# A change to a kernel

A Trainium2 kernel in Tile for eight cores. Each change is traced through the code before it is run; then its result is given, and at the end why.

## The inputs

From the reference program:

~~~python
D_MODEL = 1024
BATCH = 1
SEQ = 512
DEPTH = 1
N_ATTN_HEADS = 8
ATTN_HEAD_DIM = 64
ATTN_WIDTH = N_ATTN_HEADS * ATTN_HEAD_DIM
Q_BLOCK = 128
FORGET_BIAS_OFFSET = 3.0
N_SGU_GROUPS = 8
SGU_GROUP_DIM = 64
SGU_WIDTH = N_SGU_GROUPS * SGU_GROUP_DIM
CHUNK = 128
N_BRANCHES = 2
D_FF = 2816
RMS_EPS = 1e-6
LN_EPS = 1e-5
IN_SIZES = (ATTN_WIDTH, ATTN_WIDTH, ATTN_WIDTH, N_ATTN_HEADS, SGU_WIDTH, SGU_WIDTH, N_BRANCHES * D_MODEL)
IN_WIDTH = sum(IN_SIZES)
SPLIT_POINTS = tuple(sum(IN_SIZES[:i + 1]) for i in range(len(IN_SIZES) - 1))
kernel_name = "macaron_fox_sgu_gated_hybrid"
_drawn_inputs = setup_float32
def setup_float32(seed: int = 0) -> dict:
    key = jax.random.key(0)
    ks = jax.random.split(key, 20)
    f32 = jnp.float32
    def nrm(k, shape, scale):
        return jax.random.normal(k, shape, f32) * scale
    L = DEPTH
    return {
        "x": nrm(ks[0], (BATCH, SEQ, D_MODEL), 1.0),
        "ffn1_norm": 1.0 + nrm(ks[1], (L, D_MODEL), 0.05),
        "ffn1_w_in": nrm(ks[2], (L, D_MODEL, 2 * D_FF), D_MODEL ** -0.5),
        "ffn1_w_out": nrm(ks[3], (L, D_FF, D_MODEL), D_FF ** -0.5),
        "mix_norm": 1.0 + nrm(ks[4], (L, D_MODEL), 0.05),
        "w_in": nrm(ks[5], (L, D_MODEL, IN_WIDTH), D_MODEL ** -0.5),
        "b_forget": FORGET_BIAS_OFFSET + nrm(ks[6], (L, N_ATTN_HEADS), 0.1),
        "b_gate": nrm(ks[7], (L, N_BRANCHES * D_MODEL), 0.1),
        "sgu_ln_gain": 1.0 + nrm(ks[8], (L, SGU_WIDTH), 0.05),
        "sgu_ln_bias": nrm(ks[9], (L, SGU_WIDTH), 0.05),
        "sgu_w_spatial": nrm(ks[10], (L, N_SGU_GROUPS, CHUNK, CHUNK), CHUNK ** -0.5),
        "sgu_b_spatial": 1.0 + nrm(ks[11], (L, N_SGU_GROUPS, CHUNK), 0.1),
        "w_up_attn": nrm(ks[12], (L, ATTN_WIDTH, D_MODEL), ATTN_WIDTH ** -0.5),
        "w_up_sgu": nrm(ks[13], (L, SGU_WIDTH, D_MODEL), SGU_WIDTH ** -0.5),
        "w_out": nrm(ks[14], (L, D_MODEL, D_MODEL), D_MODEL ** -0.5),
        "ffn2_norm": 1.0 + nrm(ks[15], (L, D_MODEL), 0.05),
        "ffn2_w_in": nrm(ks[16], (L, D_MODEL, 2 * D_FF), D_MODEL ** -0.5),
        "ffn2_w_out": nrm(ks[17], (L, D_FF, D_MODEL), D_FF ** -0.5),
        "final_norm": 1.0 + nrm(ks[18], (D_MODEL,), 0.05),
    }
def setup_float32(seed=0):
    import zlib
    import numpy as np
    out = dict(_drawn_inputs(seed))
    spreads = {}
    factors = {'b_forget': 53.872,
     'b_gate': 3.461,
     'sgu_ln_gain': 5.337,
     'sgu_ln_bias': 5.196,
     'ffn2_norm': 3.132}
    for name, (base, spread) in spreads.items():
        noise = np.random.default_rng([zlib.crc32(name.encode()), seed]).standard_normal(out[name].shape)
        drawn = base * np.exp(spread * noise) if base else spread * noise
        out[name] = __import__('jax').numpy.asarray(drawn.astype(out[name].dtype))
    for name, factor in factors.items():
        out[name] = (out[name] * factor).astype(out[name].dtype)
    return out
def setup_inputs():
    return {k: jnp.asarray(v).astype(jnp.bfloat16) for k, v in setup_float32(0).items()}
~~~

## The kernel

This version passes the check below.

~~~python
from concourse import mybir
import concourse.bass as bass
from concourse.masks import make_identity
AX = ("core_a", "core_b", "hbm")
F32 = mybir.dt.float32
BF = mybir.dt.bfloat16
ACT = mybir.ActivationFunctionType
OP = mybir.AluOpType
AXX = mybir.AxisListType.X
G = [list(range(8))]
WJ = [128, 128, 96]
HID = 352
def input_shard_spec():
    return {
        "ffn1_w_out": (None, AX, None),
        "ffn2_w_out": (None, AX, None),
        "sgu_w_spatial": (None, AX, None, None),
        "sgu_b_spatial": (None, AX, None),
        "sgu_ln_gain": (None, AX),
        "sgu_ln_bias": (None, AX),
        "b_forget": (None, AX),
        "mix_norm": (None, AX),
        "ffn2_norm": (None, AX),
        "final_norm": (AX,),
    }
def kernel(tc, ins, outs):
    nc = tc.nc
    out = outs[0][0]
    V, S, P, T, SP = nc.vector, nc.scalar, nc.gpsimd, nc.tensor, nc.sync
    pid = nc.sync.partition_id()
    ET = mybir.EngineType
    from contextlib import ExitStack
    with ExitStack() as es:
        cst = es.enter_context(tc.sbuf_pool(name="cst", bufs=1))
        wk = es.enter_context(tc.sbuf_pool(name="wk", bufs=2))
        ps = es.enter_context(tc.psum_pool(name="ps", bufs=8))
        es.enter_context(tc.manual_schedule(engines={ET.PE, ET.Activation, ET.DVE, ET.SP, ET.Pool}))
        def bank(dtype=F32, n=512):
            return ps.tile([128, n], dtype, name="bank", tag="bank")
        def dep(inst, name):
            tc.add_manual_dep(inst.ins, name, mybir.DependencyInfo(
                mybir.DependencyClass.Sync, mybir.DependencyReason.DATA), reason="load order")
        x = ins["x"][0]
        X0 = cst.tile([128, 8192], BF, name="X0", tag="X0")
        xr = []
        w1 = cst.tile([128, 8, 2, HID], BF, name="w1", tag="wi")
        def win_view(w):
            return w.rearrange("(k p) (two n) -> p k two n", p=128, two=2)
        w1v, w2v = win_view(ins["ffn1_w_in"][0]), win_view(ins["ffn2_w_in"][0])
        for t in range(4):
            xt = X0[:, t * 1024:(t + 1) * 1024]
            (S if t < 2 else SP).dma_start(out=xt, in_=x[t * 128:(t + 1) * 128, :])
            xr.append(xt)
            for k in ((), (0, 1), (2,), (3, 4, 5, 6, 7))[t]:
                SP.dma_start(out=w1[:, k], in_=w1v[:, k, :, bass.ds(pid * HID, HID)])
        warm = cst.tile([128, 512], BF, name="warm")
        V.memset(warm[:], 0.0)
        vec1 = cst.tile([8, 128], BF, name="vec1")
        S.dma_start(out=vec1[:], in_=ins["ffn1_norm"][0].rearrange("(k p) -> k p", p=128))
        def load_wout(nm, w):
            tt = cst.tile([128, 3, 1024], BF, name=nm, tag="wo")
            i_ = SP.dma_start(out=tt[:, 0:2, :], in_=w[0:256, :].rearrange("(j p) n -> p j n", p=128))
            SP.dma_start(out=tt[0:96, 2, :], in_=w[256:352, :])
            return tt, i_
        w1o, _ = load_wout("w1o", ins["ffn1_w_out"][0])
        xo = cst.tile([128, 4, 128], BF, name="xo")
        SP.dma_start(out=xo[:], in_=x.rearrange("(t p) n -> p t n", p=128)[:, :, bass.ds(pid * 128, 128)])
        own4 = cst.tile([4, 128], BF, name="own4")
        SP.dma_start(out=own4[0:2, :], in_=ins["b_gate"][0].rearrange("(two n) -> two n", two=2)[:, bass.ds(pid * 128, 128)])
        wsp = cst.tile([128, 128], BF, name="wsp")
        rows1 = cst.tile([1, 320], BF, name="rows1")
        def small_loads():
            P.dma_start(out=own4[2:3, :], in_=ins["mix_norm"][:, :])
            P.dma_start(out=own4[3:4, :], in_=ins["ffn2_norm"][:, :])
            P.dma_start(out=wsp[:], in_=ins["sgu_w_spatial"][0, 0])
            P.dma_start(out=rows1[:, 0:128], in_=ins["sgu_b_spatial"][0])
            P.dma_start(out=rows1[:, 128:192], in_=ins["sgu_ln_gain"][0].unsqueeze(0))
            P.dma_start(out=rows1[:, 192:256], in_=ins["sgu_ln_bias"][0].unsqueeze(0))
            P.dma_start(out=rows1[:, 256:257], in_=ins["b_forget"][0].unsqueeze(0))
        win = ins["w_in"][0].rearrange("(k p) n -> p k n", p=128)
        wvf = cst.tile([128, 8, 194], BF, name="wvf")
        wqk = cst.tile([128, 8, 128], BF, name="wqk")
        wga = cst.tile([128, 8, 128], BF, name="wga")
        wgs = cst.tile([128, 8, 128], BF, name="wgs")
        wup = cst.tile([128, 8, 128], BF, name="wup")
        wout = cst.tile([128, 8, 128], BF, name="wout")
        g4b = cst.tile([128, 128], BF, name="g4b")
        SP.dma_start(out=wvf[:, :, 0:64], in_=win[:, :, bass.ds(pid * 64 + 1024, 64)])
        SP.dma_start(out=wvf[:, :, 64:128], in_=win[:, :, bass.ds(pid * 64 + 2056, 64)])
        SP.dma_start(out=wvf[:, :, 128:192], in_=win[:, :, bass.ds(pid * 64 + 1544, 64)])
        SP.dma_start(out=wvf[:, :, 192:193], in_=win[:, :, bass.ds(pid + 1536, 1)])
        SP.dma_start(out=wqk[:, :, 0:64], in_=win[:, :, bass.ds(pid * 64, 64)])
        SP.dma_start(out=wqk[:, :, 64:128], in_=win[:, :, bass.ds(pid * 64 + 512, 64)])
        late = []
        def late_load(f):
            late.append(f)
        def up_load(hh):
            v_ = ins[("w_up_attn", "w_up_sgu")[hh]][0].rearrange("(r p) n -> p r n", p=64)
            return SP.dma_start(out=wup[hh * 64:hh * 64 + 64], in_=v_[:, :, bass.ds(pid * 128, 128)])
        w2ov = ins["ffn2_w_out"][0]
        up_load(0)
        up_load(1)
        SP.dma_start(out=wout[:], in_=ins["w_out"][0].rearrange("(r p) n -> p r n", p=128)[:, :, bass.ds(pid * 128, 128)])
        SP.dma_start(out=wga[:], in_=win[:, :, bass.ds(pid * 128 + 2568, 128)])
        late_load(lambda: [SP.dma_start(out=wgs[:], in_=win[:, :, bass.ds(pid * 128 + 3592, 128)])])
        for k in range(0, 8, 2):
            late_load(lambda k=k: [SP.dma_start(out=w2[:, k_], in_=w2v[:, k_, :, bass.ds(pid * HID, HID)])
                                   for k_ in (k, k + 1)])
        late_load(lambda: [SP.dma_start(out=w2o[:, 0:2, :], in_=w2ov[0:256, :].rearrange("(j p) n -> p j n", p=128))])
        late_load(lambda: [SP.dma_start(out=w2o[0:96, 2, :], in_=w2ov[256:352, :]),
                           SP.dma_start(out=g4b[:], in_=ins["final_norm"][:].partition_broadcast(128))])
        mark = [None]
        def load_after(n=1, name=None):
            name = name or mark[0]
            for i in range(n):
                if late:
                    for inst in late.pop(0)():
                        dep(inst, name)
        ident = cst.tile([128, 128], BF, name="ident")
        make_identity(nc, ident[:])
        identf = cst.tile([128, 128], F32, name="identf")
        P.tensor_copy(identf[:], ident[:])
        onesf = cst.tile([128, 128], F32, name="onesf")
        P.memset(onesf[:], 1.0)
        mhalf = cst.tile([128, 4], F32, name="mhalf")
        P.memset(mhalf[:], -0.5)
        halfI = cst.tile([128, 128], BF, name="halfI")
        quarI = cst.tile([128, 128], BF, name="quarI")
        onem = cst.tile([128, 1], BF, name="onem")
        negf = cst.tile([128, 128], F32, name="negf")
        one1 = cst.tile([1, 1], F32, name="one1")
        oneb = cst.tile([1, 128], BF, name="oneb")
        onec = cst.tile([128, 1], BF, name="onec")
        eps6 = cst.tile([128, 1], F32, name="eps6")
        tri = cst.tile([128, 128], F32, name="tri")
        cmask = cst.tile([128, 128], BF, name="cmask")
        wspm = cst.tile([128, 128], BF, name="wspm")
        P.memset(one1[:], 1.0)
        small_loads()
        def constants():
            P.tensor_scalar(halfI[:], ident[:], 0.5, None, OP.mult)
            P.tensor_scalar(quarI[:], ident[:], 0.25, None, OP.mult)
            P.memset(onem[:], 1.0 / 1024)
            P.memset(negf[:], -1.0)
            P.memset(oneb[:], 1.0)
            P.memset(onec[:], 1.0)
            P.memset(eps6[:], 1e-6)
            P.memset(tri[:], 1.0)
            P.affine_select(out=tri[:], in_=tri[:], compare_op=OP.is_ge, fill=0.0, base=0,
                            pattern=[[1, 128]], channel_multiplier=-1)
            P.memset(cmask[:], 0.0)
            P.affine_select(out=cmask[:], in_=cmask[:], compare_op=OP.is_ge, fill=1e30, base=0,
                            pattern=[[-1, 128]], channel_multiplier=1)
            P.affine_select(out=wspm[:], in_=wsp[:], compare_op=OP.is_ge, fill=0.0, base=0,
                            pattern=[[-1, 128]], channel_multiplier=1)
        junk = cst.tile([1, 8], F32, name="junk")
        def table(func):
            S.activation(junk[:, 0:1], one1[:], func)
        def new(nm, shape, dt=F32):
            return cst.tile(shape, dt, name=nm)
        H2 = range(2)
        rcv1 = [new(f"rcv1{h}", [128, 8, 256], BF) for h in H2]
        hg1a = [new(f"hg1a{h}", [128, 8, 256], BF) for h in H2]
        st1a = [new(f"st1a{h}", [128, 8, 2]) for h in H2]
        lsa = [new(f"lsa{h}", [128, 8, 4]) for h in H2]
        ra = [new(f"ra{h}", [128, 8, 256], BF) for h in H2]
        mga = [new(f"mga{h}", [128, 8, 256], BF) for h in H2]
        hg2a = [new(f"hg2a{h}", [128, 8, 256], BF) for h in H2]
        st2a = [new(f"st2a{h}", [128, 8, 2]) for h in H2]
        rcv2 = [new(f"rcv2{t}", [128, 8, 128], BF) for t in range(4)]
        fin = [new(f"fin{t}", [128, 8, 65]) for t in range(4)]
        cc = es.enter_context(tc.collective(
            replica_groups=G, sems=26,
            shared_outs=[b[:] for b in rcv1 + hg1a + st1a + lsa + mga + hg2a + st2a + rcv2 + fin]
            + [ra[h][q * 64:q * 64 + 64] for h in H2 for q in range(2)]))
        sems = list(cc.sems)
        def send(dst, y, gather):
            i0 = len(nc.cur_bb.bb.instructions)
            sem = sems.pop(0)
            if gather:
                inc = cc.remote_dma_broadcast_einops(dst, y, remote_sem=sem, repeat="R p f -> S p R f")
            else:
                inc = cc.remote_dma_broadcast_einops(dst, y, remote_sem=sem, rearrange="R p S f -> S p R f")
            cc.wait_inc(sem, inc, acquire=[dst])
            return nc.cur_bb.bb.instructions[i0].name
        table(ACT.Silu)
        pw = bank()
        for _ in range(6):
            T.matmul(pw[:], lhsT=warm[:, 0:128], rhs=warm[:], start=True, stop=True)
        xg = X0[:, 4096:8192].rearrange("p (k r) -> p k r", k=8)
        ss = cst.tile([128, 4], F32, name="ss")
        pv_ = bank(BF, 1024)
        T.transpose(pv_[:, 0:8], vec1[:], ident[0:8, 0:8])
        g1 = cst.tile([128, 8], F32, name="g1")
        V.tensor_copy(g1[:], pv_[:, 0:8])
        def sq_act(t):
            jk = wk.tile([128, 1024], BF, name="jk", tag="tg")
            S.activation(jk[:], xr[t], ACT.Square, accum_out=ss[:, t:t + 1])
        def sq_dve(t):
            jk3 = wk.tile([128, 1024], BF, name="jk3", tag="sb")
            V.tensor_tensor_reduce(jk3[:], xr[t], xr[t], 1.0, 0.0, OP.mult, OP.add, ss[:, t:t + 1])
        def turn_x0(h, pts, t):
            for k in range(8):
                o = (k % 4) * 256 + t * 128
                T.transpose(pts[k // 4][:, o:o + 128], xr[2 * h + t][:, k * 128:(k + 1) * 128], ident[:])
        def turn_x1(h, pts):
            for k in range(8):
                src = pts[k // 4][:, (k % 4) * 256:(k % 4 + 1) * 256]
                dst = xg[:, k, h * 256:(h + 1) * 256]
                if k % 2 == 0:
                    V.tensor_scalar(dst, src, g1[:, k:k + 1], None, OP.mult)
                else:
                    S.activation(dst, src, ACT.Copy, scale=g1[:, k:k + 1])
        def rows_rstd(nm, h, mean):
            if nm == "1":
                rq = new(f"rq{nm}{h}", [128, 2])
                V.tensor_scalar(rq[:], mean, 1.0 / 1024, 1e-6, OP.mult, OP.add)
                mean = rq[:]
            rr = new(f"rr{nm}{h}", [128, 2])
            P.tensor_tensor(rr[:], mean, mhalf[:, 0:2], OP.pow)
            return rr
        def diag(rr):
            dgs = []
            for t in range(2):
                dg = wk.tile([128, 128], F32, name="dg", bufs=4)
                V.tensor_scalar(dg[:], identf[:], rr[:, t:t + 1], None, OP.mult)
                dgs.append(dg)
            return dgs
        def spread(nm, h, dgs):
            pb = bank()
            for t in range(2):
                T.matmul(pb[:, t * 128:(t + 1) * 128], lhsT=onesf[:], rhs=dgs[t][:], start=True, stop=True)
            rs = new(f"rs{nm}{h}", [128, 256])
            V.tensor_copy(rs[:], pb[:, 0:256])
            return rs
        def evac(nm, h, j, pg, pu, rs, tanh):
            w = WJ[j]
            t1 = wk.tile([128, 256], F32, name="t1")
            V.tensor_tensor(t1[0:w], pg[0:w], rs[0:w], OP.mult)
            s1 = wk.tile([128, 256], BF, name="s1")
            if tanh:
                S.activation(s1[0:w], t1[0:w], ACT.Tanh, scale=0.5)
            else:
                S.activation(s1[0:w], t1[0:w], ACT.Silu)
            t2 = wk.tile([128, 256], BF, name="t2")
            V.tensor_tensor(t2[0:w], pu[0:w], rs[0:w], OP.mult)
            hd = new(f"{nm}h{h}{j}", [128, 256], BF)
            if tanh:
                t3 = wk.tile([128, 256], BF, name="t3")
                V.tensor_tensor(t3[0:w], t1[0:w], t2[0:w], OP.mult)
                V.scalar_tensor_tensor(hd[0:w], s1[0:w], 1.0, t3[0:w], OP.add, OP.mult)
            else:
                V.tensor_tensor(hd[0:w], s1[0:w], t2[0:w], OP.mult)
            return hd
        def in_g(p, w, j, g, rhs):
            for k in range(8):
                i_ = T.matmul(p[0:WJ[j], g * 256:(g + 1) * 256], lhsT=w[:, k, g, j * 128:j * 128 + WJ[j]],
                              rhs=rhs(k), start=k == 0, stop=k == 7)
                if g == 0 and k == 4:
                    mark[0] = i_.ins.name
        def in_j(w, j, rhs):
            p = bank()
            for g in range(2):
                in_g(p, w, j, g, rhs)
            return p[:, 0:256], p[:, 256:512]
        def out1(h, hid, dst, cts):
            for c in cts:
                po = bank()
                for kk in range(2):
                    k = 2 * c + kk
                    for j in range(3):
                        w = WJ[j]
                        mark[0] = T.matmul(po[:, kk * 256:(kk + 1) * 256], lhsT=w1o[0:w, j, k * 128:(k + 1) * 128],
                                           rhs=hid[j][0:w, :], start=j == 0, stop=j == 2).ins.name
                src = po[:].rearrange("p (s r) -> p s r", s=2)
                if c % 2 == 0:
                    V.tensor_copy(dst[:, 2 * c:2 * c + 2, :], src)
                else:
                    S.copy(dst[:, 2 * c:2 * c + 2, :], src)
        def squared(hT):
            sq = wk.tile([128, 256], BF, name="sq")
            S.activation(sq[:], hT, ACT.Square)
            return sq
        def stat_send(h, sq, dst, nm):
            pst = bank()
            for t in range(2):
                T.matmul(pst[:, t:t + 1], lhsT=sq[:, t * 128:(t + 1) * 128], rhs=onem[:], start=True, stop=True)
            st = new(f"st{nm}{h}", [128, 2])
            V.tensor_scalar(st[:], pst[:, 0:2], 1e-6 / 8, None, OP.add)
            mark[0] = send(dst, st[:], True)
        def summed(nm, h, src):
            sm = new(f"sm{nm}{h}", [128, src.shape[2]])
            V.tensor_reduce(sm[:], src.rearrange("p r f -> p f r"), AXX, OP.add)
            return sm
        nbf = cst.tile([128, 1], F32, name="nbf")
        own = cst.tile([128, 4], F32, name="own")
        hbg = cst.tile([128, 4], F32, name="hbg")
        g2, g3 = own[:, 2:3], own[:, 3:4]
        hg3 = hbg[:, 3:4]
        lngb = cst.tile([128, 64], F32, name="lngb")
        wsT = cst.tile([128, 128], BF, name="wsT")
        wsum = cst.tile([1, 128], F32, name="wsum")
        lbf = cst.tile([1, 64], F32, name="lbf")
        Bc = cst.tile([128, 64], F32, name="Bc")
        xoT = cst.tile([128, 512], BF, name="xoT")
        def prep0():
            pb = bank()
            T.matmul(pb[:, 0:4], lhsT=own4[:], rhs=ident[0:4, 0:4], start=True, stop=True)
            T.matmul(pb[:, 4:5], lhsT=oneb[:], rhs=rows1[:, 256:257], start=True, stop=True)
            T.matmul(pb[:, 64:128], lhsT=oneb[:], rhs=rows1[:, 128:192], start=True, stop=True)
            V.tensor_copy(own[:], pb[:, 0:4])
            V.tensor_scalar(nbf[:], pb[:, 4:5], -1.0, None, OP.mult)
            V.tensor_scalar(hbg[:], own[:], 0.5, None, OP.mult)
            V.tensor_copy(lngb[:], pb[:, 64:128])
            pt = bank(BF, 1024)
            for t in range(4):
                T.transpose(pt[:, t * 128:(t + 1) * 128], xo[:, t, :], ident[:])
            T.transpose(pt[:, 512:640], wspm[:], ident[:])
            S.copy(wsT[:], pt[:, 512:640])
            S.copy(xoT[:], pt[:, 0:512])
            V.tensor_copy(lbf[:], rows1[:, 192:256])
        def prep1():
            pws = bank()
            T.matmul(pws[0:1, 0:128], lhsT=onec[:], rhs=wsT[:], start=True, stop=True)
            V.tensor_copy(wsum[:], pws[0:1, 0:128])
        def prep2():
            pB = bank()
            T.matmul(pB[:, 0:64], lhsT=wsum[:], rhs=lbf[:], start=True, stop=False)
            T.matmul(pB[:, 0:64], lhsT=rows1[:, 0:128], rhs=oneb[:, 0:64], start=False, stop=True)
            S.copy(Bc[:], pB[:, 0:64])
        pts0 = [bank(BF, 1024) for _ in range(2)]
        turn_x0(0, pts0, 0)
        turn_x0(0, pts0, 1)
        turn_x1(0, pts0)
        sq_act(0)
        sq_dve(1)
        rr1 = [rows_rstd("1", 0, ss[:, 0:2]), None]
        constants()
        rs1 = [None, None]
        accA = [(bank(), bank()) for _ in range(3)]
        for k in range(8):
            for j in range(3):
                for g in range(2):
                    T.matmul(accA[j][g][0:WJ[j], 0:256], lhsT=w1[:, k, g, j * 128:j * 128 + WJ[j]],
                             rhs=xg[:, k, 0:256], start=k == 0, stop=k == 7)
            if k == 2:
                pts1 = [bank(BF, 1024) for _ in range(2)]
                turn_x0(1, pts1, 0)
                dg0 = diag(rr1[0])
            if k == 4:
                turn_x0(1, pts1, 1)
                turn_x1(1, pts1)
            if k == 6:
                rs1[0] = spread("1", 0, dg0)
        hid1 = [[], []]
        for j in range(3):
            hid1[0].append(evac("f1", 0, j, accA[j][0][:, 0:256], accA[j][1][:, 0:256], rs1[0], False))
        xB = lambda k: xg[:, k, 256:512]
        pB0 = in_j(w1, 0, xB)
        sq_act(2)
        sq_dve(3)
        rr1[1] = rows_rstd("1", 1, ss[:, 2:4])
        prep0()
        pB1 = bank()
        in_g(pB1, w1, 1, 0, xB)
        y1 = [new(f"y1{h}", [128, 8, 256], BF) for h in H2]
        out1(0, hid1[0], y1[0], (0, 1))
        dg1 = diag(rr1[1])
        out1(0, hid1[0], y1[0], (2, 3))
        send(rcv1[0][:], y1[0][:], False)
        in_g(pB1, w1, 1, 1, xB)
        pB1 = (pB1[:, 0:256], pB1[:, 256:512])
        rs1[1] = spread("1", 1, dg1)
        prep1()
        hid1[1].append(evac("f1", 1, 0, *pB0, rs1[1], False))
        hid1[1].append(evac("f1", 1, 1, *pB1, rs1[1], False))
        pB2 = in_j(w1, 2, xB)
        w2 = cst.tile([128, 8, 2, HID], BF, name="w2", tag="wi")
        load_after(2)
        prep2()
        hid1[1].append(evac("f1", 1, 2, *pB2, rs1[1], False))
        st = [dict(aT=new(f"aT{h}", [128, 256], BF)) for h in H2]
        def red1(h):
            pr = bank()
            T.matmul(pr[:, 0:256], lhsT=ident[:], rhs=xoT[:, h * 256:(h + 1) * 256], start=True, stop=False)
            for q in range(8):
                mark[0] = T.matmul(pr[:, 0:256], lhsT=halfI[:], rhs=rcv1[h][:, q, :], start=False, stop=q == 7).ins.name
            hg = new(f"hg1{h}", [128, 256], BF)
            V.tensor_scalar(hg[:], pr[:, 0:256], g2, None, OP.mult)
            send(hg1a[h][:], hg[:], True)
            st[h]["pr"] = pr
        def red1h(h):
            h1 = st[h]["h1"] = new(f"h1{h}", [128, 256])
            V.tensor_copy(h1[:], st[h]["pr"][:, 0:256])
        def red1s(h):
            st[h]["sq"] = squared(st[h]["pr"][:, 0:256])
        def red1b(h):
            stat_send(h, st[h]["sq"], st1a[h][:], "1")
        kT = new("kT", [64, 512], BF)
        cbs = new("cbs", [128, 512])
        vr = new("vr", [128, 4, 64], BF)
        sp = new("sp", [128, 4])
        def proj_rows(h, ts=(0, 1), ks=range(8)):
            d = st[h]
            if 0 in ts and 0 in ks:
                d["prow"] = bank()
            p = d["prow"]
            for t in ts:
                for k in ks:
                    mark[0] = T.matmul(p[:, t * 256:t * 256 + 193], lhsT=hg1a[h][:, k, t * 128:(t + 1) * 128],
                                       rhs=wvf[:, k, 0:193], start=k == 0, stop=k == 7).ins.name
        def proj_cols(h):
            d = st[h]
            d["pqk"] = p = bank()
            for k in range(8):
                T.matmul(p[:, 0:256], lhsT=wqk[:, k, :], rhs=hg1a[h][:, k, :], start=k == 0, stop=k == 7)
        def proj_gate(h, gi):
            d = st[h]
            if gi == 0:
                d["pg"] = bank()
                d["th"] = new(f"th{h}", [128, 2, 256])
            for k in range(8):
                i_ = T.matmul(d["pg"][:, gi * 256:(gi + 1) * 256], lhsT=(wga, wgs)[gi][:, k, :], rhs=hg1a[h][:, k, :],
                              start=k == 0, stop=k == 7)
                if k == 2:
                    mark[0] = i_.ins.name
        def gate_pre(h, gi):
            d = st[h]
            tg = d["tg"] = wk.tile([128, 256], F32, name="tg2", bufs=4)
            d["tg%d" % gi] = tg
            V.tensor_tensor(tg[:], d["pg"][:, gi * 256:(gi + 1) * 256], d["rs"][:], OP.mult)
        def gate_act(h, gi):
            d = st[h]
            S.activation(d["th"][:, gi, :], d["tg%d" % gi][:], ACT.Tanh, bias=hbg[:, gi:gi + 1], scale=0.5)
        def rstd2(h):
            d = st[h]
            d["rr"] = rows_rstd("2", h, summed("2", h, st1a[h][:])[:])
        def diag2(h):
            st[h]["dgs"] = diag(st[h]["rr"])
        def mix_ft(h):
            d = st[h]
            rr, p = d["rr"], d["prow"].rearrange("p (t c) -> p t c", t=2)
            ft = new(f"ft{h}", [128, 2])
            V.scalar_tensor_tensor(ft[:], p[:, :, 192], -1.0, rr[:], OP.mult, OP.mult)
            S.activation(sp[:, 2 * h:2 * h + 2], ft[:], ACT.Softplus, bias=nbf[:])
        def mix_g(h):
            d = st[h]
            rr, p = d["rr"], d["prow"].rearrange("p (t c) -> p t c", t=2)
            gv = d["gv"] = new(f"gv{h}", [128, 2, 64])
            lst = new(f"lst{h}", [128, 4])
            for t in range(2):
                S.activation(gv[:, t, :], p[:, t, 64:128], ACT.Gelu, scale=rr[:, t:t + 1], accum_out=lst[:, t:t + 1])
            gu = d["gu"] = new(f"gu{h}", [128, 2, 64])
            for t in range(2):
                S.activation(gu[:, t, :], p[:, t, 128:192], ACT.Gelu, scale=rr[:, t:t + 1])
            jv = wk.tile([128, 64], F32, name="jv")
            for t in range(2):
                V.tensor_tensor_reduce(jv[:], gv[:, t, :], gv[:, t, :], 1.0 / 512, 1e-5 / 8, OP.mult, OP.add, lst[:, 2 + t:3 + t])
            mix_u(h)
            send(lsa[h][:], lst[:], True)
        def mix_u(h):
            d = st[h]
            gu = d["gu"]
            d["lgu"] = lgu = new(f"lgu{h}", [128, 2, 64])
            d["bgu"] = bgu = new(f"bgu{h}", [128, 2, 64])
            P.tensor_tensor(lgu[:], gu[:], lngb[:].unsqueeze(1).to_broadcast([128, 2, 64]), OP.mult)
            P.tensor_tensor(bgu[:], gu[:], Bc[:].unsqueeze(1).to_broadcast([128, 2, 64]), OP.mult)
        def mix_spread(h):
            d = st[h]
            d["rs"] = spread("2", h, d["dgs"])
        def mix_v(h):
            d = st[h]
            p = d["prow"].rearrange("p (t c) -> p t c", t=2)
            V.tensor_tensor(vr[:, 2 * h:2 * h + 2, :], p[:, :, 0:64], d["rr"][:].unsqueeze(2).to_broadcast([128, 2, 64]), OP.mult)
        def mix_qk(h):
            d = st[h]
            rs = d["rs"]
            qT = d["qT"] = new(f"qT{h}", [64, 256], BF)
            V.scalar_tensor_tensor(qT[:], d["pqk"][0:64, 0:256], -0.125, rs[0:64], OP.mult, OP.mult)
            V.tensor_tensor(kT[:, h * 256:(h + 1) * 256], d["pqk"][64:128, 0:256], rs[64:128], OP.mult)
        def forget(h):
            d = st[h]
            gm = new(f"gm{h}", [128, 256])
            if h == 0:
                V.tensor_scalar(gm[:, 0:128], tri[:], sp[:, 0:1], None, OP.mult)
                V.tensor_scalar(gm[:, 128:256], tri[:], sp[:, 1:2], sp[:, 0:1], OP.mult, OP.add)
                pre = d["pre"] = new("pre", [128, 2])
                V.tensor_tensor(pre[:, 0:1], sp[:, 0:1], sp[:, 1:2], OP.add)
            else:
                pre = st[0]["pre"]
                V.tensor_tensor(pre[:, 1:2], pre[:, 0:1], sp[:, 2:3], OP.add)
                for t in range(2):
                    V.tensor_scalar(gm[:, t * 128:(t + 1) * 128], tri[:], sp[:, 2 + t:3 + t], pre[:, t:t + 1], OP.mult, OP.add)
            d["gm"] = gm
        def forget1(h):
            gm = st[h]["gm"]
            pcb = bank()
            for t in range(2):
                T.matmul(pcb[:, t * 128:(t + 1) * 128], lhsT=negf[:], rhs=gm[:, t * 128:(t + 1) * 128],
                         start=True, stop=True)
            st[h]["pcb"] = pcb
        def forget2(h):
            dst, src = cbs[:, h * 256:(h + 1) * 256], st[h]["pcb"][:, 0:256]
            if h == 0:
                V.tensor_copy(dst, src)
            else:
                S.copy(dst, src)
        def attend0(h):
            d = st[h]
            d["pS"] = {}
            for tt in (1, 0):
                t = 2 * h + tt
                w = (t + 1) * 128
                pS = bank()
                T.matmul(pS[:, 0:w], lhsT=d["qT"][:, tt * 128:(tt + 1) * 128], rhs=kT[:, 0:w], start=True, stop=False)
                T.matmul(pS[:, t * 128:w], lhsT=ident[:], rhs=cmask[:], start=False, stop=True)
                d["pS"][tt] = pS
        def soft(h, tt):
            d = st[h]
            w = (2 * h + tt + 1) * 128
            sb = wk.tile([128, 512], F32, name="sb")
            nm = wk.tile([128, 1], F32, name="nm", bufs=4)
            V.tensor_tensor_reduce(sb[:, 0:w], d["pS"][tt][:, 0:w], cbs[:, 0:w], 1.0, 3e38, OP.add, OP.min, nm[:])
            pe = wk.tile([128, 512], BF, name="pe")
            sm = wk.tile([128, 1], F32, name="sm", bufs=4)
            S.activation(pe[:, 0:w], sb[:, 0:w], ACT.Exp, bias=nm[:], scale=-1.0, accum_out=sm[:])
            d["e%d" % tt] = (pe, sm)
        def norm(h, tt):
            d = st[h]
            w = (2 * h + tt + 1) * 128
            pe, sm = d["e%d" % tt]
            rm = wk.tile([128, 1], F32, name="rm", bufs=4)
            V.reciprocal(rm[:], sm[:])
            pn = d["pn%d" % tt] = wk.tile([128, 512], BF, name="pn")
            V.tensor_scalar(pn[:, 0:w], pe[:, 0:w], rm[:], None, OP.mult)
        def turn(h, tt):
            d = st[h]
            pn = d["pn%d" % tt]
            pt = bank(BF, 1024)
            t = 2 * h + tt
            for k in range(t + 1):
                T.transpose(pt[:, k * 128:(k + 1) * 128], pn[:, k * 128:(k + 1) * 128], ident[:])
            d["pt%d" % tt] = pt
        def turned(h, tt):
            d = st[h]
            w = (2 * h + tt + 1) * 128
            PT = d["PT%d" % tt] = wk.tile([128, 512], BF, name="PT")
            if tt == 0:
                V.tensor_copy(PT[:, 0:w], d["pt0"][:, 0:w])
            else:
                S.copy(PT[:, 0:w], d["pt1"][:, 0:w])
        def av(h, tt):
            d = st[h]
            if tt == 1:
                d["pA"] = bank()
            t = 2 * h + tt
            for k in range(t + 1):
                T.matmul(d["pA"][0:64, tt * 128:(tt + 1) * 128], lhsT=vr[:, k, :],
                         rhs=d["PT%d" % tt][:, k * 128:(k + 1) * 128], start=k == 0, stop=k == t)
        def av_send(h):
            d = st[h]
            S.copy(d["aT"][0:64], d["pA"][0:64, 0:256])
            send(ra[h][0:64], d["aT"][0:64], True)
        def sgu0(h):
            d = st[h]
            ls = summed("l", h, lsa[h][:])
            mu2 = new(f"mu2{h}", [128, 2])
            V.scalar_tensor_tensor(mu2[:], ls[:, 0:2], 1.0 / 512 / 512, ls[:, 0:2], OP.mult, OP.mult)
            var = new(f"var{h}", [128, 2])
            V.tensor_tensor(var[:], ls[:, 2:4], mu2[:], OP.subtract)
            mu = d["mu"] = new(f"mu{h}", [128, 2])
            V.tensor_scalar(mu[:], ls[:, 0:2], 1.0 / 512, None, OP.mult)
            rv = d["rv"] = new(f"rv{h}", [128, 2])
            P.tensor_tensor(rv[:], var[:], mhalf[:, 0:2], OP.pow)
        def sgu0b(h):
            d = st[h]
            zb = d["zb"] = new(f"zb{h}", [128, 2, 64], BF)
            for t in range(2):
                V.tensor_scalar(zb[:, t, :], d["gv"][:, t, :], d["mu"][:, t:t + 1], d["rv"][:, t:t + 1], OP.subtract, OP.mult)
        def sgu1(h):
            d = st[h]
            pm = bank()
            T.matmul(pm[:, 0:128], lhsT=wsT[:], rhs=d["zb"][:].rearrange("p n c -> p (n c)"), start=True, stop=True)
            s0 = new(f"s0{h}", [128, 128])
            fl = lambda t_: t_[:].rearrange("p n c -> p (n c)")
            V.tensor_tensor(s0[:], pm[:, 0:128], fl(d["lgu"]), OP.mult)
            d["sg"] = sg = new(f"sg{h}", [128, 128], BF)
            V.tensor_tensor(sg[:], s0[:], fl(d["bgu"]), OP.add)
        def sgu2(h):
            d = st[h]
            pt = bank(BF, 1024)
            for n in range(2):
                T.transpose(pt[64:128, n * 128:(n + 1) * 128], d["sg"][:, n * 64:(n + 1) * 64], ident[:])
            V.tensor_copy(d["aT"][64:128], pt[64:128, 0:256])
            mark[0] = send(ra[h][64:128], d["aT"][64:128], True)
        def up(h):
            d = st[h]
            pu = [bank(), bank()]
            for r in range(8):
                for q in range(2):
                    T.matmul(pu[q][:, 0:256], lhsT=wup[q * 64:q * 64 + 64, r, :], rhs=ra[h][q * 64:q * 64 + 64, r, :],
                             start=r == 0, stop=r == 7)
            m = []
            for q in range(2):
                mq = wk.tile([128, 256], F32, name=f"m{q}")
                V.scalar_tensor_tensor(mq[:], d["th"][:, q, :], 1.0, pu[q][:, 0:256], OP.add, OP.mult)
                m.append(mq)
            mg = new(f"mg{h}", [128, 256], BF)
            V.tensor_tensor(mg[:], m[0][:], m[1][:], OP.add)
            send(mga[h][:], mg[:], True)
        def h1gain(h):
            d = st[h]
            h1g = d["h1g"] = new(f"h1g{h}", [128, 256])
            V.tensor_scalar(h1g[:], d["h1"][:], g3, None, OP.mult)
        def mix_out(h):
            d = st[h]
            ph = bank()
            for k in range(8):
                T.matmul(ph[:, 0:256], lhsT=wout[:, k, :], rhs=mga[h][:, k, :], start=k == 0, stop=k == 7)
            hg = new(f"hg2{h}", [128, 256], BF)
            V.scalar_tensor_tensor(hg[:], ph[:, 0:256], hg3, d["h1g"][:], OP.mult, OP.add)
            send(hg2a[h][:], hg[:], True)
            d["ph"] = ph
        def mix_out_h(h):
            d = st[h]
            ph = d["ph"]
            h2 = d["h2"] = new(f"h2{h}", [128, 256])
            V.scalar_tensor_tensor(h2[:], ph[:, 0:256], 0.5, d["h1"][:], OP.mult, OP.add)
            d["sq"] = squared(h2[:])
        def mix_out_b(h):
            stat_send(h, st[h]["sq"], st2a[h][:], "2")
        def rstd3(h):
            d = st[h]
            d["rr3"] = rows_rstd("3", h, summed("3", h, st2a[h][:])[:])
        def ffn2_in(h, j):
            d = st[h]
            d.setdefault("acc", {})[j] = in_j(w2, j, lambda k: hg2a[h][:, k, :])
        def spread3(h):
            st[h]["rs3"] = spread("3", h, diag(st[h]["rr3"]))
        def ffn2_evac(h, j):
            d = st[h]
            d.setdefault("hid", []).append(evac("f2", h, j, *d["acc"][j], d["rs3"], False))
        X1 = cst.tile([128, 8192], BF, name="X1", tag="X0")
        y2 = [X1[:, t * 1024:(t + 1) * 1024] for t in range(4)]
        res = [X1[:, (t + 4) * 1024:(t + 5) * 1024].rearrange("p (s f) -> p s f", s=8) for t in range(4)]
        pos = {}
        def out_mm(t, js):
            hid, tt = st[t // 2]["hid"], t % 2
            for h in range(2):
                if js[0] == 0:
                    pos[t, h] = bank()
                p = pos[t, h]
                for j in js:
                    w = WJ[j]
                    mark[0] = T.matmul(p[:], lhsT=hid[j][0:w, tt * 128:(tt + 1) * 128], rhs=w2o[0:w, j, h * 512:(h + 1) * 512],
                                       start=j == 0, stop=j == 2).ins.name
                if js[-1] == 2:
                    if h == 0:
                        V.tensor_copy(y2[t][:, 0:512], p[:])
                    else:
                        S.copy(y2[t][:, 512:1024], p[:])
            if js[-1] == 2:
                send(rcv2[t][:], y2[t][:].rearrange("p (s f) -> p s f", s=8), False)
        def ffn2_out(t):
            out_mm(t, (0, 1, 2))
        prs = {}
        def residual(t):
            prs[t] = bank()
            T.matmul(prs[t][:, 0:128], lhsT=st[t // 2]["h2"][:, (t % 2) * 128:(t % 2 + 1) * 128], rhs=identf[:],
                     start=True, stop=False)
        def post2(t):
            if t not in prs:
                residual(t)
            pr = prs[t]
            for q in range(8):
                T.matmul(pr[:, 0:128], lhsT=halfI[:], rhs=rcv2[t][:, q, :], start=False, stop=q == 7)
            hb = new(f"hb{t}", [128, 65])
            jk = wk.tile([128, 128], BF, name="jk2")
            S.activation(jk[:], pr[:, 0:128], ACT.Square, accum_out=hb[:, 64:65])
            V.tensor_tensor(hb[:, 0:64].bitcast(BF), pr[:, 0:128], g4b[:], OP.mult)
            send(fin[t][:], hb[:], True)
        def final(t):
            sm = wk.tile([128, 1], F32, name="fs")
            V.tensor_reduce(sm[:], fin[t][:, :, 64], AXX, OP.add)
            rc = new(f"fr{t}", [128, 1])
            if t < 2:
                sq = new(f"fq{t}", [128, 1])
                V.tensor_scalar(sq[:], sm[:], 1.0 / 1024, 1e-6, OP.mult, OP.add)
                P.tensor_tensor(rc[:], sq[:], mhalf[:, 0:1], OP.pow)
            else:
                sq = wk.tile([128, 1], F32, name="fq")
                S.activation(sq[:], sm[:], ACT.Sqrt, bias=eps6[:], scale=1.0 / 1024)
                V.reciprocal(rc[:], sq[:])
            return rc
        def store(t, rc):
            src = fin[t][:, :, 0:64].bitcast(BF)
            if t == 3:
                S.activation(res[t][:, 6:8], src[:, 6:8], ACT.Copy, scale=rc[:])
                V.tensor_scalar(res[t][:, 0:6], src[:, 0:6], rc[:], None, OP.mult)
            else:
                V.tensor_scalar(res[t][:], src, rc[:], None, OP.mult)
            i_ = SP.dma_start(out=out[t * 128:(t + 1) * 128, :], in_=X1[:, (t + 4) * 1024:(t + 5) * 1024])
            if t < 1:
                dep(i_, mark[0])
        def warmth(n):
            pw = bank()
            for _ in range(n):
                mark[0] = T.matmul(pw[:, 0:256], lhsT=warm[:, 0:128], rhs=warm[:, 0:256], start=True, stop=True).ins.name
        warmth(2)
        red1(0)
        red1h(0)
        table(ACT.Softplus)
        red1s(0)
        out1(1, hid1[1], y1[1], (0, 1))
        red1b(0)
        out1(1, hid1[1], y1[1], (2, 3))
        load_after(2)
        w2o = cst.tile([128, 3, 1024], BF, name="w2o", tag="wo")
        rstd2(0)
        send(rcv1[1][:], y1[1][:], False)
        h1gain(0)
        diag2(0)
        proj_rows(0)
        mix_ft(0)
        table(ACT.Gelu)
        forget(0)
        mix_spread(0)
        mix_v(0)
        proj_cols(0)
        forget1(0)
        mix_qk(0)
        forget2(0)
        mix_g(0)
        table(ACT.Exp)
        red1(1)
        attend0(0)
        soft(0, 1)
        red1s(1)
        soft(0, 0)
        sgu0(0)
        norm(0, 1)
        norm(0, 0)
        sgu0b(0)
        proj_gate(0, 0)
        load_after(1)
        red1b(1)
        turn(0, 1)
        turned(0, 1)
        turn(0, 0)
        turned(0, 0)
        av(0, 1)
        av(0, 0)
        av_send(0)
        table(ACT.Softplus)
        sgu1(0)
        red1h(1)
        proj_rows(1, (0,), range(4))
        sgu2(0)
        rstd2(1)
        gate_pre(0, 0)
        proj_rows(1, (0,), range(4, 8))
        proj_rows(1, (1,))
        load_after(9)
        mix_ft(1)
        table(ACT.Gelu)
        gate_act(0, 0)
        diag2(1)
        forget(1)
        proj_gate(0, 1)
        gate_pre(0, 1)
        gate_act(0, 1)
        mix_spread(1)
        up(0)
        forget1(1)
        forget2(1)
        proj_cols(1)
        mix_qk(1)
        mix_g(1)
        table(ACT.Exp)
        proj_gate(1, 0)
        attend0(1)
        soft(1, 1)
        mix_v(1)
        soft(1, 0)
        h1gain(1)
        mix_out(0)
        mix_out_h(0)
        sgu0(1)
        norm(1, 1)
        norm(1, 0)
        proj_gate(1, 1)
        turn(1, 1)
        turned(1, 1)
        turn(1, 0)
        turned(1, 0)
        mix_out_b(0)
        sgu0b(1)
        av(1, 1)
        av(1, 0)
        av_send(1)
        sgu1(1)
        gate_pre(1, 0)
        acc00 = bank()
        in_g(acc00, w2, 0, 0, lambda k: hg2a[0][:, k, :])
        sgu2(1)
        gate_pre(1, 1)
        gate_act(1, 0)
        gate_act(1, 1)
        table(ACT.Silu)
        rstd3(0)
        in_g(acc00, w2, 0, 1, lambda k: hg2a[0][:, k, :])
        st[0]["acc"] = {0: (acc00[:, 0:256], acc00[:, 256:512])}
        spread3(0)
        up(1)
        ffn2_evac(0, 0)
        ffn2_in(0, 1)
        ffn2_evac(0, 1)
        ffn2_in(0, 2)
        ffn2_evac(0, 2)
        mix_out(1)
        mix_out_h(1)
        ffn2_out(0)
        mix_out_b(1)
        rstd3(1)
        ffn2_out(1)
        ffn2_in(1, 0)
        spread3(1)
        ffn2_evac(1, 0)
        ffn2_in(1, 1)
        post2(0)
        ffn2_evac(1, 1)
        ffn2_in(1, 2)
        ffn2_evac(1, 2)
        rc0 = final(0)
        post2(1)
        ffn2_out(2)
        ffn2_out(3)
        mark3 = mark[0]
        residual(2)
        residual(3)
        rc1 = final(1)
        table(ACT.Sqrt)
        mark[0] = mark3
        store(0, rc0)
        store(1, rc1)
        post2(2)
        post2(3)
        store(2, final(2))
        store(3, final(3))
~~~

## The check

Each version is built for the chip and then run in the instruction-level simulator with its race detector on. The run must end, and the outputs must be finite and agree with the reference within bounds. A version can fail by a data race, a semaphore race, a deadlock, NaN or inf, wrong values, a read of memory that it has not written, or a refusal by the build. The simulator fills memory that was never written with NaN and refuses most reads of bytes that still belong to an earlier tile. Tile gives a tile its slot at its first write; tiles of one tag take their slots in the order in which the code first writes them, while other ready work may be reordered; a deadlock over slots is found when the kernel is built.

## Change 1, to the kernel above

~~~diff
--- before.py
+++ after.py
@@ -127,12 +127,11 @@
         halfI = cst.tile([128, 128], BF, name="halfI")
         quarI = cst.tile([128, 128], BF, name="quarI")
         onem = cst.tile([128, 1], BF, name="onem")
-        negf = cst.tile([128, 128], F32, name="negf")
         one1 = cst.tile([1, 1], F32, name="one1")
         oneb = cst.tile([1, 128], BF, name="oneb")
         onec = cst.tile([128, 1], BF, name="onec")
         eps6 = cst.tile([128, 1], F32, name="eps6")
-        tri = cst.tile([128, 128], F32, name="tri")
+        ntri = cst.tile([128, 256], F32, name="ntri")
         cmask = cst.tile([128, 128], BF, name="cmask")
         wspm = cst.tile([128, 128], BF, name="wspm")
         P.memset(one1[:], 1.0)
@@ -141,12 +140,11 @@
             P.tensor_scalar(halfI[:], ident[:], 0.5, None, OP.mult)
             P.tensor_scalar(quarI[:], ident[:], 0.25, None, OP.mult)
             P.memset(onem[:], 1.0 / 1024)
-            P.memset(negf[:], -1.0)
             P.memset(oneb[:], 1.0)
             P.memset(onec[:], 1.0)
             P.memset(eps6[:], 1e-6)
-            P.memset(tri[:], 1.0)
-            P.affine_select(out=tri[:], in_=tri[:], compare_op=OP.is_ge, fill=0.0, base=0,
+            P.memset(ntri[:], -1.0)
+            P.affine_select(out=ntri[:, 0:128], in_=ntri[:, 0:128], compare_op=OP.is_ge, fill=0.0, base=0,
                             pattern=[[1, 128]], channel_multiplier=-1)
             P.memset(cmask[:], 0.0)
             P.affine_select(out=cmask[:], in_=cmask[:], compare_op=OP.is_ge, fill=1e30, base=0,
@@ -478,33 +476,18 @@
             qT = d["qT"] = new(f"qT{h}", [64, 256], BF)
             V.scalar_tensor_tensor(qT[:], d["pqk"][0:64, 0:256], -0.125, rs[0:64], OP.mult, OP.mult)
             V.tensor_tensor(kT[:, h * 256:(h + 1) * 256], d["pqk"][64:128, 0:256], rs[64:128], OP.mult)
-        def forget(h):
-            d = st[h]
-            gm = new(f"gm{h}", [128, 256])
-            if h == 0:
-                V.tensor_scalar(gm[:, 0:128], tri[:], sp[:, 0:1], None, OP.mult)
-                V.tensor_scalar(gm[:, 128:256], tri[:], sp[:, 1:2], sp[:, 0:1], OP.mult, OP.add)
-                pre = d["pre"] = new("pre", [128, 2])
-                V.tensor_tensor(pre[:, 0:1], sp[:, 0:1], sp[:, 1:2], OP.add)
-            else:
-                pre = st[0]["pre"]
-                V.tensor_tensor(pre[:, 1:2], pre[:, 0:1], sp[:, 2:3], OP.add)
-                for t in range(2):
-                    V.tensor_scalar(gm[:, t * 128:(t + 1) * 128], tri[:], sp[:, 2 + t:3 + t], pre[:, t:t + 1], OP.mult, OP.add)
-            d["gm"] = gm
         def forget1(h):
-            gm = st[h]["gm"]
             pcb = bank()
-            for t in range(2):
-                T.matmul(pcb[:, t * 128:(t + 1) * 128], lhsT=negf[:], rhs=gm[:, t * 128:(t + 1) * 128],
-                         start=True, stop=True)
+            T.matmul(pcb[:, 0:256], lhsT=sp[:, 2 * h:2 * h + 1].to_broadcast([128, 128]), rhs=ntri[:], start=True, stop=False)
+            T.matmul(pcb[:, 128:256], lhsT=sp[:, 2 * h + 1:2 * h + 2].to_broadcast([128, 128]), rhs=ntri[:, 0:128],
+                     start=False, stop=True)
             st[h]["pcb"] = pcb
         def forget2(h):
             dst, src = cbs[:, h * 256:(h + 1) * 256], st[h]["pcb"][:, 0:256]
             if h == 0:
                 V.tensor_copy(dst, src)
             else:
-                S.copy(dst, src)
+                S.activation(dst, src, ACT.Identity, bias=cbs[:, 255:256])
         def attend0(h):
             d = st[h]
             d["pS"] = {}
@@ -658,7 +641,10 @@
                     if h == 0:
                         V.tensor_copy(y2[t][:, 0:512], p[:])
                     else:
-                        S.copy(y2[t][:, 512:1024], p[:])
+                        m = 768 if t == 3 else 1024
+                        S.copy(y2[t][:, 512:m], p[:, 0:m - 512])
+                        if t == 3:
+                            V.tensor_copy(y2[t][:, 768:1024], p[:, 256:512])
             if js[-1] == 2:
                 send(rcv2[t][:], y2[t][:].rearrange("p (s f) -> p s f", s=8), False)
         def ffn2_out(t):
@@ -676,8 +662,11 @@
                 T.matmul(pr[:, 0:128], lhsT=halfI[:], rhs=rcv2[t][:, q, :], start=False, stop=q == 7)
             hb = new(f"hb{t}", [128, 65])
             jk = wk.tile([128, 128], BF, name="jk2")
-            S.activation(jk[:], pr[:, 0:128], ACT.Square, accum_out=hb[:, 64:65])
+            if t < 2:
+                S.activation(jk[:], pr[:, 0:128], ACT.Square, accum_out=hb[:, 64:65])
             V.tensor_tensor(hb[:, 0:64].bitcast(BF), pr[:, 0:128], g4b[:], OP.mult)
+            if t >= 2:
+                V.tensor_tensor_reduce(jk[:], pr[:, 0:128], pr[:, 0:128], 1.0, 0.0, OP.mult, OP.add, hb[:, 64:65])
             send(fin[t][:], hb[:], True)
         def final(t):
             sm = wk.tile([128, 1], F32, name="fs")
@@ -723,16 +712,15 @@
         proj_rows(0)
         mix_ft(0)
         table(ACT.Gelu)
-        forget(0)
         mix_spread(0)
         mix_v(0)
         proj_cols(0)
-        forget1(0)
         mix_qk(0)
-        forget2(0)
         mix_g(0)
         table(ACT.Exp)
         red1(1)
+        forget1(0)
+        forget2(0)
         attend0(0)
         soft(0, 1)
         red1s(1)
@@ -751,54 +739,53 @@
         av(0, 1)
         av(0, 0)
         av_send(0)
-        table(ACT.Softplus)
+        table(ACT.Gelu)
         sgu1(0)
         red1h(1)
         proj_rows(1, (0,), range(4))
         sgu2(0)
         rstd2(1)
         gate_pre(0, 0)
+        gate_act(0, 0)
         proj_rows(1, (0,), range(4, 8))
         proj_rows(1, (1,))
         load_after(9)
-        mix_ft(1)
-        table(ACT.Gelu)
-        gate_act(0, 0)
+        mix_g(1)
         diag2(1)
-        forget(1)
         proj_gate(0, 1)
         gate_pre(0, 1)
         gate_act(0, 1)
+        table(ACT.Softplus)
+        mix_ft(1)
+        table(ACT.Exp)
+        up(0)
         mix_spread(1)
-        up(0)
+        proj_cols(1)
+        mix_qk(1)
         forget1(1)
         forget2(1)
-        proj_cols(1)
-        mix_qk(1)
-        mix_g(1)
-        table(ACT.Exp)
+        mix_v(1)
+        attend0(1)
         proj_gate(1, 0)
-        attend0(1)
         soft(1, 1)
-        mix_v(1)
         soft(1, 0)
-        h1gain(1)
+        sgu0(1)
         mix_out(0)
-        mix_out_h(0)
-        sgu0(1)
         norm(1, 1)
         norm(1, 0)
         proj_gate(1, 1)
         turn(1, 1)
         turned(1, 1)
+        mix_out_h(0)
         turn(1, 0)
         turned(1, 0)
-        mix_out_b(0)
         sgu0b(1)
         av(1, 1)
         av(1, 0)
+        mix_out_b(0)
         av_send(1)
         sgu1(1)
+        h1gain(1)
         gate_pre(1, 0)
         acc00 = bank()
         in_g(acc00, w2, 0, 0, lambda k: hg2a[0][:, k, :])
@@ -838,12 +825,13 @@
         mark3 = mark[0]
         residual(2)
         residual(3)
-        rc1 = final(1)
         table(ACT.Sqrt)
         mark[0] = mark3
         store(0, rc0)
-        store(1, rc1)
         post2(2)
         post2(3)
-        store(2, final(2))
-        store(3, final(3))
+        store(1, final(1))
+        rc2 = final(2)
+        rc3 = final(3)
+        store(3, rc3)
+        store(2, rc2)
~~~

### Trace

1. Hunks in order.
 - Constants: `negf` and `tri` go, and `ntri` [128,256] F32 arrives, filled by Pool.
 - `forget` and `gm` go. `forget1` becomes two accumulating matmuls with `sp` columns as stationary operand, and `forget2(1)` adds a bias read from `cbs[:, 255:256]`.
 - `out_mm`: for t=3 the second half is evacuated by ScalarE and VectorE together.
 - `post2`: for t>=2 the sum of squares moves from ScalarE to `V.tensor_tensor_reduce`.
 - Schedule: `forget1/2(0)` move after `red1(1)`. `mix_g(1)` moves before `mix_ft(1)`. `up(0)`, `mix_v(1)`, `h1gain(1)`, `sgu0(1)`, `mix_out_h(0)` and `mix_out_b(0)` move.
 - Tail: `final(1)` goes after `post2(3)`, and the stores run 0, 1, 3, 2.

2. Does `ntri` hold what the matmuls need? `P.memset(ntri[:], -1.0)` writes all 256 columns. The `affine_select` on columns 0:128 keeps -1 where column - partition >= 0 and writes 0 elsewhere. At partition 5, columns 0..4 become 0 and 5..127 stay -1. Columns 128:256 stay -1 everywhere. Every byte is written by `constants()`, long before `forget1(0)`.

3. Is the new cumulative sum equal to the old one? For h=0 the first matmul gives out[m,n] = sum over k of sp[k,0]*ntri[k,n].
 - Column 0 gives -sp[0,0], and column 127 gives minus the block total.
 - Columns 128..255 each give minus that total.
 - The second matmul adds the -1 triangle times `sp[:, 1:2]` into 128:256, so column 255 is minus both totals.
 - The removed `gm` gave the same, since its `tri*sp1 + sp0` was contracted with -1.

 The accumulation flags hold: `start=True` over 0:256 clears the bank's bits and sets those of its columns, so `start=False` on 128:256 adds. One bank is used, with 256 fp32 columns.

4. For h=1, the old code put `pre` into both blocks: sp0+sp1, then sp0+sp1+sp2. The new matmul pair supplies sp2's total for the second block, and `bias=cbs[:, 255:256]` supplies -(sp0+sp1) on every partition, because the broadcast stationary operand makes all output rows equal. That column is written by `forget2(0)` (`V.tensor_copy`) far earlier, and Tile orders ScalarE behind it. The write goes to columns 256:512, disjoint from column 255. The bias is a [128,1] F32 SBUF operand, which ACTIVATE takes.

5. Is `sp[:, 2*h:2*h+1].to_broadcast([128, 128])` legal as `lhsT`? Its partition dimension steps one row with count 128; the free step is 0 with count 128. Only element steps past dim 0 change, and both operands are F32. The writers are `mix_ft(0)` for columns 0:2 and `mix_ft(1)` for 2:4. Both precede the respective `forget1`.

6. Do removed names survive anywhere? `tri`, `negf`, `gm`, `pre` and both `forget` calls appear only in removed lines. Two 512-byte rows become one 1024-byte row, and two `gm` tiles vanish, so SBUF shrinks.

7. Do moved calls read before their producers?
 - `mix_g(1)` needs `rr` from `rstd2(1)` and the finished `prow`; both stand above it.
 - `mix_spread(1)` needs `diag2(1)`, which is above.
 - `up(0)` needs both `th` halves: `gate_act(0, 0)` and `gate_act(0, 1)` precede it.
 - `sgu0(1)` needs `lsa[1]`, sent inside `mix_g(1)`.
 - `h1gain(1)` precedes `mix_out(1)`, and `mix_out_h(0)` precedes `mix_out_b(0)`.
 - `soft(1, 1)` comes after `forget2(1)`.

 All producers stand first.

8. Can slots of tag "bank" run out (8)? Walking the changed stretch:
 - After `red1(1)`, one bank (`pr`) lives to `red1h(1)`. With `pcb` and two `pS` that is at most four.
 - At `proj_rows(1, ...)`: `pg` of half 0, `prow` and a transient.
 - `up(0)`: `prow` plus two.
 - `attend0(1)` and `proj_gate(1, 0)`: two `pS` and `pg`.
 - At `mix_out(0)`, `ph` joins; `turn(1, 1)` adds `pt`, and `mix_out_h(0)` then frees `ph`.
 - At `mix_out_b(0)`: `pg`, `pA` and the statistics bank.

 None reaches eight. In `wk`, `tg2` and `dg` have four slots; the two `pe` tiles reach `norm` before a third is written. No cycle forms.

9. Semaphores: the sends per half stay the same, 26 in all against `sems=26`. Each `send` pops its own semaphore, and every core runs the same order. Moving `lsa[1]` ahead only shifts which semaphore it takes.

10. In `out_mm` at t=3, ScalarE reads `p[:, 0:256]` and VectorE `p[:, 256:512]` of one bank. The Trainium skill's PSUM page counts read against read as a collision. Tile, however, serializes any two engines on one bank of a tensor, so the pair is ordered. The destinations 512:768 and 768:1024 cover the half exactly, and `send` follows both.

11. `post2` at t>=2: `V.tensor_tensor_reduce(jk[:], pr[:, 0:128], pr[:, 0:128], ...)`. `pr` is `prs[t]`, a tile from `ps`, so both tensor inputs lie in PSUM. Is this allowed? The skill's PSUM page says a VectorE instruction may take at most one tensor input from PSUM; given two, the second reads as zeros and no error is reported. Its exceptions are pointer scalars and the match pairs, and this is neither. The other two-tensor VectorE calls do not excuse it: `soft` pairs `pS` with SBUF `cbs`, `evac` pairs PSUM with `rs`, and `sq_dve` reads SBUF twice.

12. The consequence under that rule: the product is pr*0, so `hb[:, 64:65]` = 0 for t=2 and t=3 on all cores. `final(2)` sums eight zeros, takes sqrt(0 + 1e-6) = 0.001, and the reciprocal is 1000. `store` multiplies rows 256..511 by 1000 where about 1/rms belongs. The result is finite and far outside any bound. The output `jk` is BF in SBUF and the accumulator is F32, so nothing else about the call is odd.

13. The tail: `final(1)` reads `fin[1]`, sent in `post2(1)`. VectorE reaches it after `post2(3)`, whose input comes from `rcv2[3]`, sent earlier by every core. `fs` has two slots, each consumed by the next instruction. Stores 3 and 2 write distinct rows. No wait is reversed.

14. Weighing: the forget rewrite, the reordering, banks and semaphores all hold. The one fault is the double PSUM input in `post2`, which is certain on every schedule if the stated hardware rule is applied. Since the rule reports no error, wrong values are forecast ahead of a build refusal. A pass remains possible if the second read is served normally.

Verdict before the run: it gives wrong values (chance of passing: 35 in 100).

### Result

The version was refused by the build.

~~~text
AssertionError: custom_op TENSOR_TENSOR_REDUCE: in0 and in1 are both PSUM; copy one to SBUF first
~~~

## Trying a fix

Step 11 found it: `in0` and `in1` of the refused `TENSOR_TENSOR_REDUCE` are both `pr[:, 0:128]` of `post2`, for t>=2. The call needs an SBUF operand; a float32 copy keeps the sum of squares on VectorE, as the change intended.

~~~diff
--- before.py
+++ after.py
@@ -667,5 +667,7 @@
             V.tensor_tensor(hb[:, 0:64].bitcast(BF), pr[:, 0:128], g4b[:], OP.mult)
             if t >= 2:
-                V.tensor_tensor_reduce(jk[:], pr[:, 0:128], pr[:, 0:128], 1.0, 0.0, OP.mult, OP.add, hb[:, 64:65])
+                pc = wk.tile([128, 128], F32, name="pc")
+                V.tensor_copy(pc[:], pr[:, 0:128])
+                V.tensor_tensor_reduce(jk[:], pc[:], pc[:], 1.0, 0.0, OP.mult, OP.add, hb[:, 64:65])
             send(fin[t][:], hb[:], True)
         def final(t):
~~~

Both inputs become the SBUF tile `pc`, as in `sq_dve`, so the assertion no longer applies and the sum stays float32. Two `pc` slots add 1024 bytes per partition, less than the 2048 that the two `gm` tiles freed. The remaining risk is a fault the refusal hid: the step-0 `lhsT` in `forget1`, or columns 0:128 of `pcb`, whose only matmul has `stop=False`. Neither looks wrong, so a pass is likelier. Chance of passing: 80 in 100.

The patched version passed the check.

The build accepts the patched version, and its outputs pass; it was not run on a chip. The patch cures the fault for the check: both inputs of the reduction now lie in SBUF, and the sum of squares stays on VectorE as the change intended. It takes up two `pc` slots and adds a copy per tile for t>=2. The run also shows that the two risks named in the forecast, the step-0 `lhsT` and the `stop=False` columns, are harmless under this check.

## Why change 1 failed

The deciding rule is the builder's own: a VectorE reduction of this kind may not take both tensor inputs from PSUM. The Trainium skill's PSUM page gives the hardware ground, at most one tensor input from PSUM. Before the change, `S.activation` with `ACT.Square` read `pr` as its single tensor input, for every t, so the rule was never touched.

On a chip. The build refuses this version, so no program exists and nothing reaches a chip.

The trace in hindsight. Steps 11 and 12 found the right line and the right rule. Step 14 went wrong: "Since the rule reports no error, wrong values are forecast ahead of a build refusal." It took the chip's silence, which is what the page describes, for the builder's silence. The check lists "a refusal by the build" as a failure of its own, and the illegal pair of operands is fully visible when the call is traced: `pr` comes from `bank()`, with no runtime value involved.

The closing reservation, "A pass remains possible if the second read is served normally", contradicted the cited page and lifted the chance of passing to 35 without support. Step 12's arithmetic was not run. The trace named no second fault, and the patched version, which keeps the rest of change 1, shows none under the check.

To carry over. When work moves to a VectorE instruction with two tensor inputs, check which memory each input lies in: at most one may be in PSUM, pointer scalars and the match pairs aside. The builder refuses a `TENSOR_TENSOR_REDUCE` with two PSUM inputs, so forecast that refusal before any wrong value.
